# A change to a kernel

A Trainium2 kernel in raw Bass. Each change is traced through the code before it is run; then its result is given, and at the end why.

## The inputs

From the reference program:

~~~python
D_MODEL = 1024
BATCH = 1
SEQ = 1024
DEPTH = 1
D_MIX = D_MODEL
D_A = D_MIX // 2
D_B = D_MIX - D_A
HEAD_DIM = 64
N_GROUPS_A = D_A // HEAD_DIM
N_GROUPS_B = D_B // HEAD_DIM
K_SHORT = 3
K_CONFORMER = 31
K_FFN = 3
D_FF = 2816
D_IN = 3 * D_A + 2 * D_B
RMS_EPS = 1e-6
LN_EPS = 1e-5
DEPTH_2 = 2
N_A = DEPTH_2 // 2
N_B = DEPTH_2 - N_A
EXPAND = 2
A_WIDTH = EXPAND * D_MODEL
POOL_WINDOWS = (2, 4, 8, 16)
N_POOL_GROUPS = len(POOL_WINDOWS)
GROUP_WIDTH = A_WIDTH // N_POOL_GROUPS
N_HEADS = D_MODEL // HEAD_DIM
N_KV_HEADS = max(1, N_HEADS // 8)
GQA_GROUPS = N_HEADS // N_KV_HEADS
B_WIDTH = N_HEADS * HEAD_DIM
WINDOW = 128
BLOCK = 128
N_BUCKETS = 32
MAX_DISTANCE = 128
EPS = 1e-6
NEG_INF = -1e30
_drawn_inputs = setup_inputs
def setup_inputs(seed=0):
    out = dict(first_inputs(seed))
    for name, value in second_inputs(seed + 1).items():
        if name != "x":
            out[name + "_2"] = value
    return out
def setup_inputs(seed=0):
    import zlib
    import numpy as np
    out = dict(_drawn_inputs(seed))
    spreads = {}
    factors = {'conv_b_b': 4.085,
     'ln_b_b': 7.492,
     'norm_g_2': 4.152,
     'ada_b_2': 3.799,
     'a_scale_2': 3.038,
     'kv_norm_g_2': 8.0,
     'kv_ada_b_2': 8.0,
     'b_sinks_2': 64.0,
     'rel_bias_2': 3.25}
    for name, (base, spread) in spreads.items():
        noise = np.random.default_rng([zlib.crc32(name.encode()), seed]).standard_normal(out[name].shape)
        drawn = base * np.exp(spread * noise) if base else spread * noise
        out[name] = __import__('jax').numpy.asarray(drawn.astype(out[name].dtype))
    for name, factor in factors.items():
        out[name] = (out[name] * factor).astype(out[name].dtype)
    return out
~~~

## The kernel

This version passes the check below. Parts that the changes do not touch are left out, as marked.

~~~python
import math
from contextlib import ExitStack
import concourse.bass as bass
from concourse import mybir
P = 128
D = 1024
S = 1024
HALF = S // 2
KT = D // P
DM = 512
MT = DM // P
DFF = 2816
# ... lines 13 to 16 left out
HEADS, HD = 16, 64
BLOCK = 128
NB = S // BLOCK
BUCKETS, MAX_DISTANCE = 32, 128
NEG = -1e30
RLEN = 384
# ... lines 23 to 25 left out
                  ("ln_b", MT), ("ffn_g", KT), ("conv_ffn", 3 * FT), ("fin1_g", KT), ("norm2_g", 2 * KT),
                  ("ada_b", 64), ("a_scale", 16), ("kv_g", KT), ("fin2_g", KT)):
    VEC[_name] = _at
    _at += _n
# ... lines 30 to 36 stand in the diff
SLAB_PLACE = [2 * p + h for p in PAIR_PLACES for h in (0, 1)]
SLAB_PLACE += [4, 5]
SLAB_PLACE += [2 * p + h for p in (0, 1, 2, 1, 2, 1, 2, 0, 1, 2, 0, 1) for h in (0, 1)]
SLABS_USED = len(SLAB_PLACE)
NSLAB = SLABS_USED + 1
FFN_SLAB, POOL_SLAB, ATT_SLAB = 28, 94, 150
# ... lines 43 to 48 left out
ATT_TILE = POOL_TILE + 56 * GROUPS
Q_TILE = ATT_TILE + 4
Z_TILE = Q_TILE + 16
# ... lines 52 to 62 left out
    for _ in range(4):
        products(2)
    products(12, False)
    for _ in range(4):
        down()
    products(2)
    for _ in range(FFN_LOOPS - 1):
        products(2), products(2), down()
    products(2), products(2), products(2, False), down(), down()
    for _ in range(GROUPS):
# ... lines 73 to 88 left out
def refill_after(g, per=0, times=1):
    need = []
    for i in range(times):
        at = g + (per[0] * i if per else 0)
# ... lines 93 to 100 left out
def build(nc, x_in, vec_in, slab_in, ada_in, c_in, rel_in, sink_in, row_scratch, skew_scratch, out):
    f32, f32r = mybir.dt.float32, mybir.dt.float32r
    ACT, ALU, AX = mybir.ActivationFunctionType, mybir.AluOpType, mybir.AxisListType
    root = ExitStack()
    with root:
        def sb(scope, name, shape, dt=f32):
            return scope.enter_context(nc.sbuf_tensor(name, shape, dt))
        def sem(name):
            return root.enter_context(nc.semaphore(name))
        vec = sb(root, "vec", [P, NVEC])
        ones = sb(root, "ones", [P, P])
        mods = sb(root, "mods", [P, NADA])
        gains = sb(root, "gains", [P, 3 * KT])
        ada_sum = sb(root, "ada_sum", [P, 6])
        inv_count = sb(root, "inv_count", [P, 16])
        eps = sb(root, "eps", [P, 3])
        zero = sb(root, "zero", [P, 1])
        scrap = sb(root, "scrap", [P, 1])
        sinks = sb(root, "sinks", [P, HEADS])
        neg_top = sb(root, "neg_top", [P, 4, 4])
        total = sb(root, "total", [P, 4, 4])
# ... lines 122 to 128 stand in the diff
        WH = [sb(root, f"w_hi{n}", [P, 1024], f32r) for n in range(6)]
        WL = [sb(root, f"w_lo{n}", [P, 1024], f32r) for n in range(6)]
        RAW = [sb(root, f"w_raw{n}", [P, 1024]) for n in range(2)]
        with ExitStack() as s:
# ... lines 133 to 135 left out
            rel = sb(s, "rel", [HEADS, BUCKETS])
            by_distance = sb(s, "by_distance", [HEADS, RLEN])
# ... lines 138 to 140 left out
        with ExitStack() as s:
            FYH = sb(s, "ffn_y_hi", [P, 3, S], f32r)
            FYL = sb(s, "ffn_y_lo", [P, 3, S], f32r)
            ADA = sb(s, "ada_raw", [P, 6, 1024])
            c_act = sb(s, "c_act", [P, D])
            SUM_PLAIN = ADA[:, 5, :]
        with ExitStack() as s:
# ... lines 148 to 152 left out
            T = [sb(s, f"temp{n}", [P, 1044]) for n in range(3)]
        with ExitStack() as s:
            Q = sb(s, "q_then_o", [P, KT, S])
            KD = [sb(s, f"keys{n}", [P, S]) for n in range(2)]
            with ExitStack() as s2:
                BIAS = sb(s2, "bias", [P, 8, 2 * BLOCK])
                PB = [sb(s2, f"probs{n}", [P, 4, 2 * BLOCK + 1]) for n in range(4)]
                ZR = [sb(s2, "gate_raw", [P, S]), KD[0]]
            AYH = sb(s, "att_y_hi", [P, 2, S], f32r)
            AYL = sb(s, "att_y_lo", [P, 2, S], f32r)
            AZ = sb(s, "att_gate", [P, 2, S])
# ... lines 164 to 169 stand in the diff
        vec_ready = sem("vec_ready")
        x_ready = [sem(f"x_ready{n}") for n in range(8)]
        rel_ready, sink_ready = sem("rel_ready"), sem("sink_ready")
        setup_done = sem("setup_done")
        distance_blank, distance_done, rows_out, skew_out = (
            sem(n) for n in ("distance_blank", "distance_done", "rows_out", "skew_out"))
        bias_ready = [sem(f"bias_ready{n}") for n in range(4)]
        raw_ready = [sem(f"raw_ready{n}") for n in range(2)]
        keys_ready = sem("keys_ready")
        w_hi_done, slab_ready = sem("w_hi_done"), sem("slab_ready")
        tiles = sem("tiles")
        act_read, dve_read = sem("act_read"), sem("dve_read")
# ... lines 182 to 208 left out
        scored, top_done, exp_done, inv_done, normed, turned, turned_hi, turned_split, mixed, o_read = (
            sem(n) for n in ("scored", "top_done", "exp_done", "inv_done", "normed", "turned",
                             "turned_hi", "turned_split", "mixed", "o_read"))
        sink_negated, sink_set, az_ready = sem("sink_negated"), sem("sink_set"), sem("az_ready")
        mixed_copied = sem("mixed_copied")
        az_done, ay_hi, ay_lo, out_done = sem("az_done"), sem("ay_hi"), sem("ay_lo"), sem("out_done")
        def hs(half):
            return slice(HALF * half, HALF * half + HALF)
        def body(t, half=None):
# ... lines 218 to 221 left out
        SUMS_BEFORE = {MIX: 0, FFN: 1, POOL: 2, FIN1: 3, KV: 4, FIN2: 5}
# ... lines 223 to 228 left out
        def quarter(q):
# ... lines 230 to 237 left out
        LN_ORDER = [(half, 2 * pair + e) for pair in range(MT // 2) for half in range(2) for e in range(2)]
        def first_chunk(u):
            return 1 if (u % 16) // 2 == 0 else 0
        def chunks(u, chunk=0):
            return sum(2 - first_chunk(w) for w in range(u)) + max(0, chunk - first_chunk(u))
# ... lines 243 to 250 left out
        def piece(n, m):
            if (n, m) in POOL_LOWS:
                at = HALF * (pool_lows(n, m) % 2)
                if n in (KV, ATT):
                    return PB[3][:, :, :].rearrange("p a b -> p (a b)")[:, 4 + at:4 + at + HALF]
                return T[1][:, 16 + at:16 + at + HALF]
            return bank[6 + m % 2]
        def values(n, group):
            return bank[4 + n].rearrange("p (b c) -> p b c", b=4)[:, :, HD * group:HD * group + HD]
        def mixed_part(side, part):
# ... lines 261 to 270 stand in the diff
            return 2 * STATS_BEFORE[n] + half + 1
        def gain(n, k):
            if n == FFN:
                return v("ffn_g", k)
# ... lines 275 to 278 left out
            at = KT * {POOL: 0, KV: 1, ATT: 2}[n] + k
            return gains[:, at:at + 1]
        def shift(n, k):
            if n not in (POOL, KV, ATT):
                return None
            at = {POOL: SHIFT0, KV: SHIFTKV, ATT: SHIFT1}[n] + k
            return mods[:, at:at + 1]
        block = root.enter_context(nc.Block())
        @block.sync
        def _(sp):
# ... lines 289 to 309 left out
            for n in range(2):
                if n:
                    sp.wait_ge(keys_ready, 16)
                keys = slab_in[ATT_SLAB + n, :, :].rearrange("p (k c) -> p k c", k=KT)[:, :, HD * n:HD * n + HD]
# ... lines 314 to 327 left out
        def _(gp):
            gp.wait_ge(setup_done, 1)
            def split(g, at, place, refill):
                if at >= 6:
                    gp.wait_ge(tiles, refill)
# ... lines 333 to 355 left out
            def sums(n, free=None, first=0, last=16):
# ... lines 357 to 359 left out
                for m in range(first, last):
                    half, k = divmod(m, 8)
                    dst = sum_place(n, half)
# ... lines 363 to 406 left out
            for j in range(MT):
# ... lines 408 to 410 left out
                for half in range(2):
                    gp.wait_ge(act_read, 16 + 6 * j + 3 + half)
                    scale_value(T[1], half)
                    gp.wait_ge(value_scaled, values_scaled[0])
                    nc.gpsimd.tensor_tensor(body(T[2], half), body(T[0], half), body(T[1], half), ALU.mult
                                            ).then_inc(prod_done, 1)
                for n in range(2):
                    gp.wait_ge(tap_made, 3 * j + n + 2)
                    nc.gpsimd.tensor_tensor(body(T[0]), body(T[0]), body(T[1]), ALU.add).then_inc(tap_added, 1)
# ... lines 420 to 423 left out
                for half in range(2):
                    gp.wait_ge(act_read, 16 + 6 * j + 5 + half)
                    scale_value(T[1], half)
                    gp.wait_ge(value_scaled, values_scaled[0])
                    y = body(T[0], half)
                    nc.gpsimd.tensor_tensor(y, y, body(T[1], half), ALU.mult).then_inc(my_done, 1)
                if j == MT - 1:
                    lows(24, 25)
                for half in range(2):
                    gp.wait_ge(my_hi, 2 * j + half + 1)
                    nc.gpsimd.tensor_tensor(MYL[j // 2][:, j % 2, hs(half)], body(T[0], half),
                                            MYH[j // 2][:, j % 2, hs(half)].bitcast(f32), ALU.subtract).then_inc(my_lo, 1)
# ... lines 436 to 453 left out
            gp.wait_ge(p_done, 2)
# ... lines 455 to 458 left out
            with gp.Fori(0, GROUPS - 1) as i:
# ... lines 460 to 471 left out
            lows(ATT_SLAB + 5, ATT_SLAB + 6)
            piece_low(ATT, 10)
            piece_low(ATT, 13)
            lows(ATT_SLAB + 6, ATT_SLAB + 8)
# ... lines 476 to 499 stand in the diff
            straight(ATT_SLAB + 15, ATT_SLAB + 16)
            gp.wait_ge(mixed, 32)
            straight(ATT_SLAB + 16, SLABS_USED)
            sums(FIN2, (az_done, 8), last=8)
            for q in range(2):
                for e in range(1, (8, 5)[q]):
                    gp.wait_ge(square_done, 16 * SUMS_BEFORE[FIN2] + 8 + 8 * q + e + 1)
                    if e > 1:
                        gp.wait_ge(sum_done, quarter_sums(q, e - 1))
                    nc.gpsimd.tensor_tensor(quarter_sum(q), quarter_square(8 * q) if e == 1 else quarter_sum(q),
                                            quarter_square(8 * q + e), ALU.add).then_inc(sum_done, 1)
        @block.tensor
        def _(pe):
            def products(dst, terms):
                for n, (wh, wl, xh, xl) in enumerate(terms):
                    nc.tensor.matmul(dst, wh, xh, start=n == 0, stop=False)
                    nc.tensor.matmul(dst, wh, xl, start=False, stop=False)
                    last = nc.tensor.matmul(dst, wl, xh, start=False, stop=n == len(terms) - 1)
# ... lines 518 to 521 left out
            def columns(dst, terms):
                for b in range(4):
                    for n, (summed, weight) in enumerate(terms):
                        last = nc.tensor.matmul(dst[:, b:b + 1], summed[:, P * b:P * b + P], weight[:, 0:1],
# ... lines 526 to 535 left out
            def slab_tile(t, place, half, at=None):
# ... lines 537 to 540 left out
                products(bank[t % 4] if at is None else at, terms).then_inc(tiles, 1)
# ... lines 542 to 547 left out
            def gated_pair(t, g, norm, before=()):
                pe.wait_ge(slab_ready, g + 2)
                place = SLAB_PLACE[g]
                for half in range(2):
                    for reader, count in before:
                        pe.wait_ge(reader, count - 2 + 2 * half)
                    for k in range(KT):
# ... lines 555 to 565 left out
                        for n in range(2):
                            dst, wh, wl = bank[(t + 2 * half + n) % 4], WH[place + n][:, cols], WL[place + n][:, cols]
# ... lines 568 to 649 left out
            def ffn_pairs(i):
                t, g, a, d = FFN_TILE + 4 + 24 * i, FFN_SLAB + 2 + 6 * i, 44 + 8 * i, 64 + 16 * i
                at = FFN_SLAB + 2
# ... lines 653 to 683 left out
            def pool_turn(i, first_turn=False, last_turn=False):
# ... lines 685 to 725 left out
                def down(n, j, first):
                    pe.wait_ge(slab_ready, g + n + 2)
                    place = SLAB_PLACE[POOL_SLAB + n]
                    for m in range(16):
# ... lines 730 to 736 left out
                        if first and m < 4:
                            pe.wait_ge(act_read, a + 16 - 3 + m)
# ... lines 739 to 741 left out
                        products(bank[(j + m) % 4], [(WH[place + r][:, cols], WL[place + r][:, cols],
                                                      GYH[:, r, hs(half)], GYL[:, r, hs(half)])
                                                     for r in range(2)]).then_inc(tiles, 1)
# ... lines 745 to 757 left out
            gated_pair(Q_TILE, ATT_SLAB + 2, ATT, [(act_read, 196)])
# ... lines 759 to 761 left out
            for b in range(NB):
                last = nc.tensor.transpose(bank[4 + b // 4][:, P * (b % 4):P * (b % 4) + P],
                                           VT[:, P * b:P * b + P], ident[:, :])
# ... lines 765 to 768 left out
            def second_gate(j):
                pe.wait_ge(slab_ready, ATT_SLAB + 12 + j // 2 + 1)
                pe.wait_ge(top_done, 4 * (31 + j // 2))
                slab_tile(Z_TILE + 4 + j, SLAB_PLACE[ATT_SLAB + 12] + j // 2, j % 2, at=bank[4 + j])
            def gate_step(n):
                tile, k = divmod(n, KT)
                e, half = divmod(tile, 2)
                if k == 0:
                    pe.wait_ge(slab_ready, ATT_SLAB + 10 + e + 1)
                    pe.wait_ge(act_read, 212 + tile)
                cols = slice(P * k, P * k + P)
                place = SLAB_PLACE[ATT_SLAB + 10] + e
                wh, wl, xh, xl = WH[place][:, cols], WL[place][:, cols], HH[:, k, hs(half)], HL[:, k, hs(half)]
                nc.tensor.matmul(bank[3], wh, xh, start=k == 0, stop=False)
                nc.tensor.matmul(bank[3], wh, xl, start=False, stop=False)
# ... lines 784 to 817 stand in the diff
                for part in range(2):
                    for chunk in range(first_chunk(u), 2):
                        if part:
                            pe.wait_ge(turned_split, chunks(u, chunk + 1))
                        last = nc.tensor.matmul(bank[2], V[group][:, blk - 1 + chunk, :], PT[part][:, chunk, :],
                                                start=(part, chunk) == (0, first_chunk(u)), stop=(part, chunk) == (1, 1))
                last.then_inc(mixed, 1)
            for u in range(32 + 4):
                if u < 32:
                    scores(u)
# ... lines 828 to 836 left out
                if 3 <= u < 35:
                    if u == 3:
                        pe.wait_ge(act_read, 212)
                    turn(u - 3)
            pe.wait_ge(turned_split, chunks(32))
            pe.wait_ge(act_read, 216)
# ... lines 843 to 847 left out
            for is_down in (1, 0, 1, 0):
                if is_down:
                    pe.wait_ge(ay_lo, 2 * done + 2)
# ... lines 851 to 866 left out
            for j in range(40):
                half, n, e = min(j // 16, 1), 1 if j > 23 else j // 8 % 2, j % 8
                if j in (0, 8):
                    pe.wait_ge(ay_lo, 6 + 2 * n)
# ... lines 871 to 880 left out
                yh, yl = ((AYH, AYL), (HH, HL))[n]
                tokens = hs(half) if j < 24 else quarter((j - 24) // 8)
                dst = bank[(t + j) % 4] if j < 24 else bank[(t + j) % 4][:, 0:256]
# ... lines 884 to 896 left out
        def _(act):
# ... lines 898 to 906 left out
            def square(n, m):
                half, k = divmod(m, 8)
                at = 14 * SUMS_BEFORE[n] + 7 * half
# ... lines 910 to 954 left out
            def read_tile(t, dst, func=ACT.Copy, scale=1.0):
                count, b = t if isinstance(t, tuple) else (t, t % 4)
                act.wait_ge(tiles, count + 1)
                nc.scalar.activation(dst, bank[b], func, scale=scale).then_inc(act_read, 1)
# ... lines 959 to 961 left out
            def plain(m):
# ... lines 963 to 965 left out
                nc.scalar.activation(HH[:, k, hs(half)], X[:, k, hs(half)], ACT.Identity, bias=zero[:, :],
                                     scale=v("mix_g", k)).then_inc(plain_hi, 1)
# ... lines 968 to 1013 left out
            def tap(j, n):
                nc.scalar.activation(body(T[min(n, 1)]), T[2][:, 15 + n:15 + n + S], ACT.Identity, bias=zero[:, :],
                                     scale=v("conv_a", 3 * j + n)).then_inc(tap_made, 1)
# ... lines 1017 to 1051 left out
            for half in range(2):
                act.wait_ge(ln_var, half + 1)
                nc.scalar.activation(stat_col[:, half, :], bank[4 + half][:, 0:4], ACT.Sqrt, bias=eps[:, 1:2],
                                     scale=1.0 / DM).then_inc(ln_root, 1)
# ... lines 1056 to 1130 left out
            def pool_turn(g, first_turn=False):
# ... lines 1132 to 1137 left out
                for n in range(4):
                    for half in range(2):
                        act.wait_ge(p_done, 4 * g + n + 1)
                        at = n + 2 * half if first_turn and n < 2 else 2 * n + half
                        read_tile((t + at, at % 4), body(T[0], half))
                    if first_turn and n == 1:
                        nc.scalar.copy(PH[:, 0, :], body(T[1])).then_inc(p_hi, 1)
# ... lines 1145 to 1150 left out
                    act.wait_ge(tiles, t - 16)
# ... lines 1152 to 1154 left out
                    nc.scalar.copy(PH[:, n, :], body(T[1])).then_inc(p_hi, 1)
# ... lines 1156 to 1164 left out
                def y_his(first, base, free):
                    act.wait_ge(tiles, free)
                    for m, (e, half) in enumerate(((0, 0), (1, 0), (0, 1), (1, 1))):
                        act.wait_ge(dve_read, base + m + 1)
                        nc.scalar.copy(GYH[:, e, hs(half)], body(T[1 + e], half)).then_inc(gy_hi, 1)
                y_his(0, d, t)
                for n in range(2):
                    act.wait_ge(dve_read, d + 4)
                    for half in range(2):
                        read_tile((t + 16 + 2 * n + half, (2 * n + half) % 4), SZ[:, n, hs(half)], ACT.Silu)
# ... lines 1175 to 1182 left out
            def key_copy(half, m):
                if m == 4:
                    read_tile(t + 2 * half + 1, VT[:, hs(half)])
                    return
                n, side = divmod(m, 2)
                ins = nc.scalar.copy(KD[n][HD * side:HD * side + HD, hs(half)],
                                     bank[(t + 2 * half) % 4][HD * n:HD * n + HD, :])
                if m == 3:
                    ins.then_inc(act_read, 1)
            def between_keys(m):
                if m == 7:
                    weight_his(ATT_SLAB + 2, ATT_SLAB + 4)
                if m == 10:
                    act.wait_ge(tiles, t + 2)
# ... lines 1197 to 1206 stand in the diff
                hi(ATT, m)
                if m in (1, 4):
                    weight_his(ATT_SLAB + 4 + m // 4, ATT_SLAB + 5 + m // 4)
# ... lines 1210 to 1223 stand in the diff
                act.wait_ge(v_turned, n + 1)
                for group in range(2):
# ... lines 1226 to 1232 stand in the diff
                if u >= 4:
                    w = u - 4
                    act.wait_ge(mixed, w + 1)
                    for side in range(2):
                        nc.scalar.copy(mixed_place(w, side), mixed_part(side, 1)).then_inc(mixed_copied, 1)
                if 3 <= u < 35:
                    w = u - 3
                    for chunk in range(first_chunk(w), 2):
# ... lines 1241 to 1251 stand in the diff
                if u == 32:
                    act.wait_ge(act_read, 216)
                    for e in range(2):
                        nc.scalar.activation(ZR[e][:, :], ZR[e][:, :], ACT.Silu).then_inc(az_ready, 1)
# ... lines 1256 to 1265 stand in the diff
                for e in range(2):
                    act.wait_ge(az_done, 2 * n - 1 + e)
                    for half in range(2):
                        m = 2 * e + half
                        read_tile((t + m, 4 + m if n == 1 else (t + m) % 4), AZ[:, e, hs(half)], ACT.Silu)
# ... lines 1271 to 1277 stand in the diff
            for m in range(8):
                act.wait_ge(dve_read, 432 + 8 + m + 1)
                square(FIN2, m)
            mean_root(FIN2, 0)
            def quarter_root(q):
                act.wait_ge(stat_done, 2 * STATS_BEFORE[FIN2] + 2 + q)
                nc.scalar.activation(stat_col[:, 1, 2 * q:2 * q + 2], psum[:, 6:8, 0] if q else bank[5][:, 0:2], ACT.Sqrt,
                                     bias=eps[:, 0:1], scale=1.0 / D).then_inc(root_done, 1)
            for i in range(16):
                q, e = divmod(i, 8)
                act.wait_ge(dve_read, 432 + 24 + i + 1)
                act.wait_ge(sum_done, quarter_sums((i - 4) // 8, (i - 4) % 8) if i > 3 else quarter_sums(-1, 7))
                nc.scalar.activation(quarter_square(i), X[:, e, quarter(q)], ACT.Square).then_inc(square_done, 1)
# ... lines 1291 to 1294 left out
        def _(dve):
            steps = [0]
            def step(ins):
                steps[0] += 1
                ins.then_inc(dve_step, 1)
# ... lines 1300 to 1303 left out
            def scaled(n, m):
# ... lines 1305 to 1312 left out
                nc.vector.scalar_tensor_tensor(piece(n, m), X[:, k, hs(half)], gain(n, k), bank[4 + half],
                                               ALU.mult, ALU.mult).then_inc(norm_done, 1)
            def low(n, m):
# ... lines 1316 to 1320 left out
                if shift(n, k) is None:
                    ins = nc.vector.tensor_tensor(HL[:, k, hs(half)], src, HH[:, k, hs(half)].bitcast(f32), ALU.subtract)
                else:
                    ins = nc.vector.scalar_tensor_tensor(HL[:, k, hs(half)], src, shift(n, k),
                                                         HH[:, k, hs(half)].bitcast(f32), ALU.add, ALU.subtract)
                ins.then_inc(lo_done, 1)
# ... lines 1327 to 1352 left out
            def add_down(t, b0, d, gate=None, behind=None):
                dve.wait_ge(dve_read, d)
                for j in range(16):
# ... lines 1356 to 1359 left out
                    if gate is None:
                        ins = nc.vector.tensor_tensor(part, src, part, ALU.add)
                    else:
                        ins = nc.vector.scalar_tensor_tensor(part, src, mods[:, gate + e:gate + e + 1], part,
# ... lines 1364 to 1393 left out
            def first_sum(m):
# ... lines 1395 to 1400 left out
                dst = body(T[2], half)
# ... lines 1402 to 1426 left out
            def conv_taps(first, last):
                for n in range(first, last):
# ... lines 1429 to 1431 left out
                    window = u[:, 1 + tap:1 + tap + S]
# ... lines 1433 to 1486 left out
            def ln_add(half, j):
                dst = body(T[2], half)
# ... lines 1489 to 1527 left out
            def ffn_conv(f, a, first_step, taps, free=True, last=False):
# ... lines 1529 to 1531 left out
                ins = nc.vector.tensor_scalar(ACC, T[0][:, 15:15 + S], taps(0), None, ALU.mult)
                ins.then_inc(dve_step, 1)
                dve.wait_ge(dve_step, first_step + 1)
                ins = nc.vector.scalar_tensor_tensor(ACC, T[0][:, 16:16 + S], taps(1), ACC, ALU.mult, ALU.add)
# ... lines 1536 to 1550 left out
            def ada_products(turn, at, count):
                dve.wait_ge(ada_loaded, 16 * turn + 16)
                dve.wait_ge(ada_read, turn + 1)
                for n in range(count):
                    ins = nc.vector.tensor_tensor_reduce(out=ADA[:, n, :], in0=ADA[:, n, :], in1=c_act[:, :], scale=1.0,
# ... lines 1556 to 1596 left out
            def last_low(half):
                dve.wait_ge(f_hi, FT + half)
                nc.vector.tensor_tensor(FYL[:, 2, hs(half)], bank[6 + half], FYH[:, 2, hs(half)].bitcast(f32),
                                        ALU.subtract).then_inc(f_lo, 1)
# ... lines 1601 to 1608 left out
            for g in range(GROUPS):
                w = POOL_WINDOWS[g]
                t, a, d = POOL_TILE + 56 * g, 128 + 16 * g, 240 + 40 * g
                for n in range(4):
                    dve.wait_ge(act_read, a + 2 * n + 2)
# ... lines 1614 to 1619 left out
                    for m in range(g + 1):
                        dst = order[m]
# ... lines 1622 to 1629 left out
                    nc.vector.tensor_tensor(T[1][:, 16:16 + edge], T[1][:, 16:16 + edge], T[0][:, 16:16 + edge],
                                            ALU.subtract).then_inc(p_done, 1)
# ... lines 1632 to 1637 left out
                def group_y(first, t0, gates_read, d0):
                    for half in range(2):
                        for e in range(2):
                            m = 2 * half + e
                            dve.wait_ge(tiles, t0 + m + 1)
                            dve.wait_ge(act_read, gates_read)
                            nc.vector.scalar_tensor_tensor(body(T[1 + e], half), bank[m], v("a_scale", 4 * g + first + e),
                                                           SZ[:, e, hs(half)], ALU.mult, ALU.mult).then_inc(dve_read, 1)
                        for e in range(2):
                            m = 2 * half + e
                            dve.wait_ge(gy_hi, 8 * g + 2 * first + m + 1)
                            nc.vector.tensor_tensor(GYL[:, e, hs(half)], body(T[1 + e], half),
                                                    GYH[:, e, hs(half)].bitcast(f32), ALU.subtract).then_inc(gy_lo, 1)
# ... lines 1651 to 1656 left out
                group_y(2, t + 36, a + 16, d + 20)
                if g == GROUPS - 1:
                    dve.wait_ge(gy_lo, 8 * GROUPS)
                add_down(t + 40, 0, d + 24, GATE0,
# ... lines 1661 to 1666 stand in the diff
                    nc.vector.tensor_tensor(V[group][:, 4 * n:4 * n + 4, HD:2 * HD], values(n, group),
                                            V[group][:, 4 * n:4 * n + 4, 0:HD].bitcast(f32), ALU.subtract
# ... lines 1669 to 1689 stand in the diff
                    dve.wait_ge(mixed_copied, 2 * w + side + 1)
                    dst = mixed_place(w, side)
                    ins = nc.vector.tensor_tensor(dst, mixed_part(side, 0), dst, ALU.add)
                ins.then_inc(o_read, 1)
            def gated(n):
                for e in range(2):
                    if n == 0:
                        dve.wait_ge(az_ready, e + 1)
                        dve.wait_ge(o_read, 16)
# ... lines 1699 to 1711 stand in the diff
                if u == 35:
                    gated_lo(0)
                if 1 <= u < 33:
                    r = (u - 1) % 4
                    dve.wait_ge(exp_done, u)
                    nc.vector.reciprocal(total[:, r, :], total[:, r, :]).then_inc(inv_done, 1)
# ... lines 1718 to 1721 left out
                if 3 <= u < 35:
                    w = u - 3
                    for chunk in range(first_chunk(w), 2):
                        dve.wait_ge(turned_hi, chunks(w, chunk + 1))
                        nc.vector.tensor_tensor(PT[1][:, chunk, :], bank[chunk], PT[0][:, chunk, :].bitcast(f32),
                                                ALU.subtract).then_inc(turned_split, 1)
# ... lines 1728 to 1746 left out
            for j in range(40):
# ... lines 1748 to 1750 left out
                dve.wait_ge(tiles, first + j + 1)
                part = X[:, e, hs(half) if j < 24 else quarter((j - 24) // 8)]
                src = bank[(first + j) % 4] if j < 24 else bank[(first + j) % 4][:, 0:256]
                nc.vector.scalar_tensor_tensor(part, src, mods[:, GATE1 + e:GATE1 + e + 1], part,
                                               ALU.mult, ALU.add).then_inc(dve_read, 1)
# ... lines 1756 to 1768 left out
def kernel(x, norm_mix_g, w_in, conv_a_w, conv_b_w, conv_b_b, ln_b_g, ln_b_b, w_out, norm_ffn_g, w_gate, w_up,
# ... lines 1770 to 1839 left out
    skew_scratch = nc.dram_tensor("skew_scratch", (HEADS, P, RLEN), f32, kind="Internal").ap()
# ... lines 1841 to 1844 left out
~~~

## The check

Each version is built for the chip and then run in the instruction-level simulator with its race detector on. The run must end, and the outputs must be finite and agree with the reference within bounds. A version can fail by a data race, a semaphore race, a deadlock, NaN or inf, wrong values, a read of memory that it has not written, or a refusal by the build. The simulator fills memory that was never written with NaN and refuses most reads of bytes that still belong to an earlier tile.

## Change 1, to the kernel above

~~~diff
--- before.py
+++ after.py
@@ -30,7 +30,8 @@
 NVEC = _at
 NADA = 64
 SHIFT0, SCALE0, GATE0, SHIFT1, SCALE1, GATE1, SHIFTKV, SCALEKV = 0, 8, 16, 24, 32, 40, 48, 56
-HEAD_ORDER = [4 * q + o for q in range(HEADS // 4) for o in (0, 2, 1, 3)]
+HEAD_ORDER = [2 * (4 * g + 2 * (n % 2) + b) + n // 2 for g in range(2) for n in range(4) for b in range(2)]
+WINDOW = 192
 PAIR_PLACES = ([n % 3 for n in range(14)]
                + [2] + [0, 1, 2] * 10 + [0, 1]
                + [2, 0, 1, 2, 0, 1, 0] * GROUPS)
@@ -122,7 +123,8 @@
         ident = sb(root, "ident", [P, P])
         stat_col = sb(root, "stat_column", [P, 2, 4])
         gain_sq = sb(root, "fin1_gain_squared", [P, KT])
-        sb(root, "lead_in", [P, 88])
+        sink_rows = sb(root, "sink_rows", [P, HEADS // 2])
+        sb(root, "lead_in", [P, 80])
         X = sb(root, "stream", [P, KT, S])
         HH = sb(root, "norm_hi", [P, KT, S], f32r)
         HL = sb(root, "norm_lo", [P, KT, S], f32r)
@@ -164,6 +166,7 @@
         V = [w[:, :].rearrange("p (b c) -> p b c", b=NB) for w in (WH[0], WL[0])]
         PT = [w[:, :].rearrange("p (k h q) -> p k (h q)", k=2, h=4) for w in (WH[1], WL[1])]
         VT = ZR[0]
+        QP = Q[:, :, :].rearrange("p (n b) c -> p n (b c)", b=2)
         psum = root.enter_context(nc.psum_tensor("psum", [P, 8, 512], f32))
         bank = [psum[:, n, :] for n in range(8)]
         ACC = psum[:, 6:8, :].rearrange("p a b -> p (a b)")
@@ -261,10 +264,23 @@
             cols = slice(2 * BLOCK * side, 2 * BLOCK * side + 2 * BLOCK)
             return bank[2][HD * part:HD * part + HD, cols].rearrange("p (a b) -> p a b", a=2)
         def mixed_place(w, side):
-            group, rest = divmod(w, 16)
-            blk, quarter = divmod(rest, 2)
-            tile = 4 * group + 2 * quarter
-            return Q[HD * side:HD * side + HD, tile:tile + 2, BLOCK * blk:BLOCK * blk + BLOCK]
+            group, sub = divmod(w, 16)
+            return QP[HD * side:HD * side + HD, 2 * group:2 * group + 2, BLOCK * sub:BLOCK * sub + BLOCK]
+        def query_tile(tile, half=None):
+            pair = QP[:, tile // 2, :].rearrange("p (s b q) -> p s b q", b=2, q=HD)
+            return pair[:, :, tile % 2, :] if half is None else pair[:, 8 * half:8 * half + 8, tile % 2, :]
+        def by_window(row):
+            return row.rearrange("p (s q) -> p s q", q=HD)
+        def hidden(u):
+            return max(0, 2 - u % 16) * HD
+        def window_at(u):
+            return HD if u % 2 else 1
+        def sink_at(u):
+            return slice(2 * BLOCK, 2 * BLOCK + 1) if u % 2 else slice(hidden(u), hidden(u) + 1)
+        def window(u):
+            return slice(window_at(u) + hidden(u), window_at(u) + WINDOW)
+        def window_and_sink(u):
+            return slice(HD + hidden(u), 2 * BLOCK + 1) if u % 2 else slice(hidden(u), 1 + WINDOW)
         def stat_bank(n, half):
             return bank[(6 if n == FIN1 else 4) + half]
         def spreads(n, half):
@@ -476,24 +492,26 @@
             straight(ATT_SLAB + 8, ATT_SLAB + 9)
             straight(ATT_SLAB + 9, ATT_SLAB + 10)
             gp.wait_ge(lo_done, dve_lows(ATT, 15))
-            gp.wait_ge(sink_ready, 16)
-            nc.gpsimd.tensor_tensor(sinks[:, :], zero[:, :].to_broadcast([P, HEADS]), sinks[:, :], ALU.subtract
-                                    ).then_inc(sink_negated, 1)
-            gp.wait_ge(sink_negated, 1)
+            for r in range(4):
+                nc.gpsimd.memset(PB[r][:, :, 0:HD] if r % 2 else PB[r][:, :, 1 + WINDOW:], 0.0)
+            gp.wait_ge(sink_negated, 2)
             def set_sinks(u):
-                heads = sinks[:, 8 * (u // 16) + 4 * (u % 2):8 * (u // 16) + 4 * (u % 2) + 4]
-                nc.gpsimd.tensor_tensor(PB[u % 4][:, :, 2 * BLOCK:], heads.unsqueeze(2),
+                heads = sink_rows[:, 4 * (u // 16):4 * (u // 16) + 4]
+                nc.gpsimd.tensor_tensor(PB[u % 4][:, :, sink_at(u)], heads.unsqueeze(2),
                                         zero[:, :].unsqueeze(2).to_broadcast([P, 4, 1]), ALU.add).then_inc(sink_set, 1)
             for u in range(4):
                 set_sinks(u)
             for u in range(32):
-                lo = BLOCK if (u % 16) // 2 == 0 else 0
                 gp.wait_ge(inv_done, u + 1)
-                if u + 4 < 32:
+                if u + 4 < 32 and u + 4 != 16:
                     set_sinks(u + 4)
-                nc.gpsimd.tensor_tensor(PB[u % 4][:, :, lo:2 * BLOCK], PB[u % 4][:, :, lo:2 * BLOCK],
-                                        total[:, u % 4, :].unsqueeze(2).to_broadcast([P, 4, 2 * BLOCK - lo]),
+                probs = PB[u % 4][:, :, window(u)]
+                nc.gpsimd.tensor_tensor(probs, probs,
+                                        total[:, u % 4, :].unsqueeze(2).to_broadcast([P, 4, WINDOW - hidden(u)]),
                                         ALU.mult).then_inc(normed, 1)
+                if u == 14:
+                    gp.wait_ge(turned, chunks(13))
+                    set_sinks(16)
                 if u in (1, 6, 12, 18, 24):
                     g = ATT_SLAB + {1: 10, 6: 11, 12: 12, 18: 13, 24: 14}[u]
                     straight(g, g + 1)
@@ -784,34 +802,33 @@
                 last = nc.tensor.matmul(bank[3], wl, xh, start=False, stop=k == KT - 1)
                 if k == KT - 1:
                     last.then_inc(tiles, 1)
-            def quad(u):
-                group, rest = divmod(u, 16)
-                blk, quarter = divmod(rest, 2)
-                return group, blk, 4 * group + 2 * quarter
             def scores(u):
-                group, blk, q_tile = quad(u)
+                group, sub = divmod(u, 16)
                 if u >= 2:
                     pe.wait_ge(top_done, 4 * (u - 1))
-                lo = BLOCK if blk == 0 else 0
-                keys = slice(BLOCK * blk - BLOCK + lo, BLOCK * blk + BLOCK)
+                lo = hidden(u)
+                keys = slice(HD * sub - BLOCK + lo, HD * sub + HD)
                 for pos in range(4):
                     rows = slice(HD * (pos // 2), HD * (pos // 2) + HD)
                     dst = bank[4 + 2 * (u % 2) + pos // 2]
-                    last = nc.tensor.matmul(dst[:, 256 * (pos % 2) + lo:256 * (pos % 2) + 256],
-                                            Q[rows, q_tile + pos % 2, BLOCK * blk:BLOCK * blk + BLOCK],
+                    last = nc.tensor.matmul(dst[:, 256 * (pos % 2) + lo:256 * (pos % 2) + WINDOW],
+                                            QP[rows, 2 * group + pos % 2, BLOCK * sub:BLOCK * sub + BLOCK],
                                             KD[group][rows, keys], start=True, stop=True)
                 last.then_inc(scored, 1)
             def turn(u):
                 pe.wait_ge(normed, u + 1)
+                at = 1 - u % 2
                 for chunk in range(first_chunk(u), 2):
                     if u:
                         pe.wait_ge(turned_split, chunks(u - 1, chunk + 1))
                     for pos in range(4):
                         last = nc.tensor.transpose(bank[chunk][:, P * pos:P * pos + P],
-                                                   PB[u % 4][:, pos, BLOCK * chunk:BLOCK * chunk + BLOCK], ident[:, :])
+                                                   PB[u % 4][:, pos, at + BLOCK * chunk:at + BLOCK * chunk + BLOCK],
+                                                   ident[:, :])
                     last.then_inc(turned, 1)
             def mix_values(u):
-                group, blk, _ = quad(u)
+                group, rest = divmod(u, 16)
+                blk = rest // 2
                 pe.wait_ge(turned_hi, chunks(u + 1))
                 if u >= 1:
                     pe.wait_ge(o_read, u)
@@ -1197,10 +1214,15 @@
                 if 10 <= m < 15:
                     key_copy(0, m - 10)
             norm_after_down(KV, 384, between_keys)
+            def read_query(t, tile, half):
+                act.wait_ge(tiles, t + 1)
+                nc.scalar.activation(query_tile(tile, half), by_window(bank[t % 4]), ACT.Copy, scale=HD ** -0.5
+                                     ).then_inc(act_read, 1)
             def load_bias(n):
-                act.dma_start(BIAS[:, 4 * (n % 2):4 * (n % 2) + 4, :],
-                              bass.AP(skew_scratch.tensor, skew_scratch.offset + 4 * n * RLEN * P + BLOCK - 1,
-                                      [[RLEN - 1, P], [RLEN * P, 4], [1, 2 * BLOCK]])).then_inc(bias_ready[n], 16)
+                group, b = divmod(n, 2)
+                act.dma_start(BIAS[HD * b:HD * b + HD, 4 * group:4 * group + 4, 0:WINDOW],
+                              bass.AP(skew_scratch.tensor, skew_scratch.offset + (8 * group + b) * RLEN * P + BLOCK - 1,
+                                      [[RLEN - 1, HD], [2 * RLEN * P, 4], [1, WINDOW]])).then_inc(bias_ready[n], 16)
             for m in range(16):
                 if m == 8:
                     act.wait_ge(tiles, t + 4)
@@ -1210,14 +1232,14 @@
                 if 8 <= m < 13:
                     key_copy(1, m - 8)
             act.wait_ge(skew_out, 16)
-            load_bias(0)
-            load_bias(1)
+            for n in range(4):
+                load_bias(n)
             t = Q_TILE
             for n in range(4):
                 for j, (e, half) in enumerate([(0, 0), (1, 0), (0, 1), (1, 1)] if n == 0 else
                                               [(0, 0), (0, 1), (1, 0), (1, 1)]):
                     if n < 3:
-                        read_tile(t + 4 * n + j, Q[:, 2 * n + e, hs(half)], scale=HD ** -0.5)
+                        read_query(t + 4 * n + j, 2 * n + e, half)
                     if n == 0 and j % 2:
                         weight_his(ATT_SLAB + 6 + j // 2, ATT_SLAB + 7 + j // 2)
             for n in range(2):
@@ -1226,7 +1248,7 @@
                     nc.scalar.copy(V[group][:, 4 * n:4 * n + 4, 0:HD], values(n, group)).then_inc(v_hi, 1)
             for u in range(32 + 4):
                 if u < 4:
-                    read_tile(Q_TILE + 12 + u, Q[:, 6 + u // 2, hs(u % 2)], scale=HD ** -0.5)
+                    read_query(Q_TILE + 12 + u, 6 + u // 2, u % 2)
                 if u in (7, 15, 23, 31):
                     n = (7, 15, 23, 31).index(u)
                     read_tile((Z_TILE + n, 3), ZR[n // 2][:, hs(n % 2)])
@@ -1241,11 +1263,11 @@
                         act.wait_ge(turned, chunks(w, chunk + 1))
                         nc.scalar.copy(PT[0][:, chunk, :], bank[chunk]).then_inc(turned_hi, 1)
                 if u < 32:
-                    lo = BLOCK if (u % 16) // 2 == 0 else 0
-                    act.wait_ge(sink_set, u + 1)
+                    act.wait_ge(sink_set, 19 if u == 16 else u + 1)
                     for pos in range(4):
                         act.wait_ge(top_done, 4 * u + pos + 1)
-                        ins = nc.scalar.activation(PB[u % 4][:, pos, lo:], PB[u % 4][:, pos, lo:], ACT.Exp,
+                        probs = PB[u % 4][:, pos, window_and_sink(u)]
+                        ins = nc.scalar.activation(probs, probs, ACT.Exp,
                                                    bias=neg_top[:, u % 4, pos:pos + 1], scale=-1.0,
                                                    accum_out=total[:, u % 4, pos:pos + 1])
                     ins.then_inc(exp_done, 1)
@@ -1256,10 +1278,7 @@
                 if u == 33:
                     for e in range(2):
                         act.wait_ge(az_done, e + 1)
-                        nc.scalar.copy(AYH[:, e, :], Q[:, e, :]).then_inc(ay_hi, 1)
-                if u in (14, 15):
-                    act.wait_ge(top_done, 4 * u + 4)
-                    load_bias(u - 12)
+                        nc.scalar.copy(by_window(AYH[:, e, :]), query_tile(e)).then_inc(ay_hi, 1)
             act.wait_ge(o_read, 32)
             t = Z_TILE + 4
             for n in range(1, 4):
@@ -1271,7 +1290,7 @@
                 act.wait_ge(tiles, Z_TILE + (48 if n == 3 else 8 + 16 + 20 * (n - 1)))
                 for e in range(2):
                     act.wait_ge(az_done, 2 * n + e + 1)
-                    nc.scalar.copy((HH if n == 3 else AYH)[:, e, :], Q[:, 2 * n + e, :]).then_inc(ay_hi, 1)
+                    nc.scalar.copy(by_window((HH if n == 3 else AYH)[:, e, :]), query_tile(2 * n + e)).then_inc(ay_hi, 1)
                 t += 20
             act.wait_ge(az_done, 8)
             load_roots()
@@ -1661,6 +1680,11 @@
                          behind=(lambda j: apply_early(KV, j)) if g == GROUPS - 1 else None)
             apply(KV, 16 - STAT_AT[KV])
             apply(ATT)
+            dve.wait_ge(sink_ready, 16)
+            for b in range(2):
+                rows = slice(HD * b, HD * b + HD)
+                nc.vector.tensor_scalar(sink_rows[rows, :], sinks[rows, :].rearrange("p (n b) -> p n b", b=2)[:, :, b],
+                                        -1.0, None, ALU.mult).then_inc(sink_negated, 1)
             for n in range(2):
                 for group in range(2):
                     dve.wait_ge(v_hi, 2 * n + 2)
@@ -1669,21 +1693,21 @@
                                             ).then_inc(v_split, 1)
             def soften(u):
                 group, rest = divmod(u, 16)
-                blk, quarter = divmod(rest, 2)
-                r, lo = u % 4, BLOCK if blk == 0 else 0
-                if rest < 2:
-                    dve.wait_ge(bias_ready[2 * group + quarter], 16)
+                r, lo = u % 4, hidden(u)
+                if rest == 0:
+                    for b in range(2):
+                        dve.wait_ge(bias_ready[2 * group + b], 16)
                 dve.wait_ge(scored, u + 1)
                 if u >= 4:
                     dve.wait_ge(turned, chunks(u - 3))
                 if u == 0:
-                    dve.wait_ge(sink_negated, 1)
+                    dve.wait_ge(sink_negated, 2)
                 for pos in range(4):
-                    head = 8 * group + 4 * quarter + pos
-                    scores = bank[4 + 2 * (u % 2) + pos // 2][:, 256 * (pos % 2) + lo:256 * (pos % 2) + 256]
-                    nc.vector.tensor_tensor_reduce(out=PB[r][:, pos, lo:2 * BLOCK], in0=scores,
-                                                   in1=BIAS[:, 4 * quarter + pos, lo:], scale=-1.0,
-                                                   scalar=sinks[:, head:head + 1], op0=ALU.add, op1=ALU.min,
+                    at = 4 * group + pos
+                    scores = bank[4 + 2 * (u % 2) + pos // 2][:, 256 * (pos % 2) + lo:256 * (pos % 2) + WINDOW]
+                    nc.vector.tensor_tensor_reduce(out=PB[r][:, pos, window(u)], in0=scores,
+                                                   in1=BIAS[:, at, lo:WINDOW], scale=-1.0,
+                                                   scalar=sink_rows[:, at:at + 1], op0=ALU.add, op1=ALU.min,
                                                    accum_out=neg_top[:, r, pos:pos + 1]).then_inc(top_done, 1)
             def keep_mixed(w):
                 for side in range(2):
@@ -1699,13 +1723,14 @@
                     else:
                         dve.wait_ge(act_read, 212 + 4 * n + 2 * e + 2)
                     z = ZR[e][:, :] if n == 0 else AZ[:, e, :]
-                    nc.vector.tensor_tensor(Q[:, 2 * n + e, :], Q[:, 2 * n + e, :], z, ALU.mult).then_inc(az_done, 1)
+                    nc.vector.tensor_tensor(query_tile(2 * n + e), query_tile(2 * n + e), by_window(z), ALU.mult
+                                            ).then_inc(az_done, 1)
             def gated_lo(n):
                 for e in range(2):
                     dve.wait_ge(ay_hi, 2 * n + e + 1)
                     yh, yl = (HH, HL) if n == 3 else (AYH, AYL)
-                    nc.vector.tensor_tensor(yl[:, e, :], Q[:, 2 * n + e, :], yh[:, e, :].bitcast(f32), ALU.subtract
-                                            ).then_inc(ay_lo, 1)
+                    nc.vector.tensor_tensor(by_window(yl[:, e, :]), query_tile(2 * n + e),
+                                            by_window(yh[:, e, :].bitcast(f32)), ALU.subtract).then_inc(ay_lo, 1)
             for u in range(32 + 4):
                 if u < 32:
                     soften(u)
~~~

### Trace

1. Hunks in order.
 - `HEAD_ORDER` is rebuilt and `WINDOW = 192` is added.
 - `sink_rows` [P, 8] is added; `lead_in` shrinks from 88 to 80 columns.
 - `QP` is a view of `Q`.
 - `mixed_place` changes, and `query_tile`, `by_window`, `hidden`, `window`, `sink_at` and `window_and_sink` are added.
 - GpSimd: four PB memsets, `sink_negated` to 2, `set_sinks` moved for unit 16, and a new `turned` wait.
 - PE: `scores`, `turn` and `mix_values` use 64-query units (banks 0, 1, 2, 4 to 7).
 - ACT: `read_query`, four `load_bias` calls up front, the `sink_set` wait, the exp range and the AYH/HH copies.
 - DVE: `sink_rows` is made, and `soften`, `gated` and `gated_lo` change.

2. Do heads and layout agree? `query_tile(tile)` puts tile t in pair t//2, at columns 128s + 64(t%2) + q. Unit (group, sub), `pos`, reads `QP[rows, 2 * group + pos % 2, BLOCK * sub:...]` on rows of side pos//2. Columns 64b..64b+63 are then tile 2(2·group + pos%2) + b, head 2·tile + pos//2. `HEAD_ORDER[8g+2n+b]` is 2(4g+2(n%2)+b)+n//2, the same with n = pos. Group 0 gives 0,2,4,6,1,3,5,7, a permutation. The host lines that apply it are left out; the old list matched the old positions the same way.

3. Bias. `load_bias(n)` starts at head position 8·group+b and steps by two positions, four times, into rows 64b. The element for query q and column c is skew column 127 − q + c, which is 255 − distance when distance = q − c + 128. Keys start at 64·sub − 128 and queries at 64·sub, so the distance is right. The largest column is 127 + 191 = 318 < 384. The shapes are [64, 4, 192] on both sides. Distances of 128 and above, or negative, were also read through this row in the old form.

4. Could the early loads of n = 2, 3 overwrite BIAS in use? The slots are 4·group..+4, so group 1 uses 4 to 7. The old `load_bias(1)` wrote slots 4 to 7 at this same point, and nothing rewrites them later. `soften` waits both semaphores of a group at `rest == 0` (u = 0 and 16). Each DMA has its own semaphore. Closed.

5. Columns of PB.
 - u=0: hidden 128, keys 0:64, window 129:193, sink 128, turn chunk 1 reads 129:257.
 - u=1: hidden 64, keys 0:128, window 128:256, sink 256, turn reads 128:256.
 - u=2: keys 0:192, window 1:193, sink 0, turn reads 1:129 and 129:257 against V blocks 0 and 1.
 - u=3: keys 64:256, window 64:256, turn reads 0:128 and 128:256, again blocks 0 and 1.
 - u=31: sub 15, keys 832:1024, V blocks 6 and 7.

 Key 64 of u=3 lands at row 64 of chunk 0, which is right. Padding 193:257 (even) and 0:64 (odd) is zero by the memsets, and slot parity equals unit parity. Do later writes spoil the padding? The windows and sinks listed never enter it.

6. Are the memsets ordered against the transposes? They precede the multiply on GpSimd, which increments `normed`, and `turn` waits `normed`. Each Q7 core takes its share of instructions in order, and completion needs all eight cores, as the Trainium skill says in its GPSIMD reference. A completed multiply therefore covers the memset. The memsets do not overlap the sink columns (128 or 0 against 193:257; 256 against 0:64). PB[3] also held pieces of ATT. The memsets follow `piece_low(ATT, 13)` on the same queue and the wait `dve_lows(ATT, 15)`. The old sink write at flat columns 256, 513, 770 and 1027 touched both halves of that piece area after the same wait. A core that reads its partitions first then writes those same partitions, and the `w_hi_done` wait inside `straight`, behind `piece_low(ATT, 13)`, shows that piece complete before the memsets.

7. Sink for unit 16: column 128 of PB[0] lies inside unit 12's window 1:193. Does it overwrite unit 12's live probabilities? Iteration 12 skips it (`u + 4 != 16`). Iteration 14 waits `turned, chunks(13)`, meaning units 0 to 12 are turned, then writes. `soften(16)` writes 129:193 only. Closed by that wait. Other even sinks, unit 0's apart (column 128, outside the 129:257 that its turn reads), sit at column 0, which no turn of an even unit reads. Odd sinks sit at 256, outside 0:256. `inv_done` shows that the prior exp has read the column.

8. Counts of `sink_set`: units 0 to 3 give 4, and iterations 0 to 11 give 16 (unit 15). Iteration 13 gives 17 (unit 17). Iteration 14 gives 18 (unit 18), then 19 (unit 16). Iteration 15 gives 20 (unit 19). ACT waits 19 for u=16, 18 for u=17, 19 for u=18 and 20 for u=19, and each covers its sink.

9. Does the new wait close a cycle? GpSimd iteration 14 needs `inv_done` 15 (exp 14), and its own `normed` 15 is issued before the wait. `chunks(13)` needs `turn(12)` in PE trip 15. That needs `normed` 13 and the splits of unit 11, which DVE makes in trip 14 after ACT's trip 14. None of these needs ACT's trip 16 exp. `soften(16)` needs turned `chunks(13)` too, and again nothing later. ACT trip 16 first wants `mixed` 13 and `turned` of unit 13, reached with `normed` 14. No cycle.

10. Sink values. DVE waits `sink_ready` 16 and negates `sinks` viewed (n b) into rows 64b, so column 4g+pos on partition half b is head position 8g+2pos+b. Two increments feed `sink_negated`; GpSimd and `soften(0)` both wait 2. DVE makes them before v_split and does not depend on set sinks. Closed. SBUF growth is 8 columns added, 8 removed.

11. Are queries present at `scores(0)`, which now needs tiles 0 to 3 instead of 0 and 1? ACT copies tiles 0 to 5 before its `v_hi` copies out of banks 4 and 5. `scores(0)` writes banks 4 and 5, so it must follow the V reads; that PE wait is in left-out lines. ACT is strict FIFO, so waiting on those reads covers the tiles. Group 1 starts at u=16, after `pe.wait_ge(act_read, 212)` at u=3; 196 plus 16 query copies is 212.

12. PSUM: each score matmul writes 192 − lo columns within its 256 slot, all with start=True and no accumulation, and `soften` reads exactly that range. Row sides go to separate banks. Columns 192:256 are unread.

13. Outputs. `mixed_place(w, side)` writes the unit's own query columns, and only `scores(w)` read them, earlier. `mixed_part` side and a match pos//2 and pos%2. `query_tile(2n+e)` lies in pair n: pairs 0 and 1 belong to group 0, and `gated(0)` waits `o_read` 16. Shapes are [P,16,64] on all operands; `read_query` has [P,8,64]. AYH overlays BIAS, but ACT writes it at u=33, after exp 31 waited `top_done` 128. AYL overlays PB[0] and most of PB[1], and is written at DVE trip 35, after unit 31's split.

14. Names: `window` in `conv_taps` is a local of that function and does not hide the new helper in `soften`. `quad` has no printed caller left. WAR on `total` and `neg_top` is unchanged.

15. No fault follows from the printed lines. The riskiest access is `set_sinks(16)` into column 128 of a live slot, closed by `gp.wait_ge(turned, chunks(13))` and ACT's wait for 19. The remaining risk is the unprinted PE wait before `scores(0)`. The forecast is a pass.

Verdict before the run: it passes the check (chance of passing: 87 in 100).

### Result

The version passed the check. It also gave the right result on a Trainium2 chip.

## Why change 1 passed

A near version failed with a data race:

~~~text
RaceCondition: Serialization hazard (Pool instruction with Q7 core 4 reading SBUF partitions 64-79 then Pool instruction with Q7 core 0 reading SBUF partitions 64-79): the earlier instruction is Pool instruction #355 and engine Pool is only synchronized with Pool instructions through #354 when the current instruction issues; two Q7 cores both reading, or both writing, the same 16 SBUF partitions at the same time can corrupt data and hang the Pool engine (seen on trn2 hardware). Make the Pool engine wait for the earlier instruction's completion before it issues the current one.
Earlier instruction:
[cut]
~~~

From that version to this one:

~~~diff
--- before.py
+++ after.py
@@ -493,10 +493,4 @@
             straight(ATT_SLAB + 9, ATT_SLAB + 10)
             gp.wait_ge(lo_done, dve_lows(ATT, 15))
-            gp.wait_ge(sink_ready, 16)
-            for b in range(2):
-                rows = slice(HD * b, HD * b + HD)
-                heads = sinks[rows, :].rearrange("p (n b) -> p n b", b=2)[:, :, b]
-                nc.gpsimd.tensor_tensor(sink_rows[rows, :], zero[rows, :].to_broadcast([HD, HEADS // 2]), heads, ALU.subtract
-                                        ).then_inc(sink_negated, 1)
             for r in range(4):
                 nc.gpsimd.memset(PB[r][:, :, 0:HD] if r % 2 else PB[r][:, :, 1 + WINDOW:], 0.0)
@@ -1687,4 +1681,9 @@
             apply(KV, 16 - STAT_AT[KV])
             apply(ATT)
+            dve.wait_ge(sink_ready, 16)
+            for b in range(2):
+                rows = slice(HD * b, HD * b + HD)
+                nc.vector.tensor_scalar(sink_rows[rows, :], sinks[rows, :].rearrange("p (n b) -> p n b", b=2)[:, :, b],
+                                        -1.0, None, ALU.mult).then_inc(sink_negated, 1)
             for n in range(2):
                 for group in range(2):
~~~

The half-split of the sinks is where it could most easily have broken. Both versions need `sink_rows` filled separately for partitions 0-63 and 64-127. The near version did this on Pool, with operands `zero[rows, :]` and `sinks[rows, :]`. For `b = 1` they start at partition 64, so Q7 core 0 reads partitions 64-79. A Pool instruction starting at partition 0 and reaching past partition 63 has core 4 read them.

The message reports exactly that pair: core 4, then core 0, with Pool synchronized only through #354 while #355 is still open. The `b = 0` operands end at partition 63, so the earlier instruction is likely a full-height one in front of the loop, such as one of `straight(ATT_SLAB + 9, ATT_SLAB + 10)`. The message is cut before naming it. The Pool waits on `lo_done` and `sink_ready` do not wait for that instruction.

The passing version makes the two halves with `nc.vector.tensor_scalar(sink_rows[rows, :], ...)`, which uses no Q7 core, and hands them over with `gp.wait_ge(sink_negated, 2)`. The printed Pool memsets, `set_sinks` and multiplies cover partitions from 0, so each core keeps its own 16. The deciding rule comes from the message: two Q7 cores must not both read, or both write, the same 16 partitions at once. The chip run of this version was right; the near version on a chip is not run.

The trace in hindsight. Step 10 checked the halves' values and the count of 2, but never asked why the negation sits on DVE. Step 6 came closest, with "A core that reads its partitions first then writes those same partitions", yet it did not test an operand starting at partition 64. The recount of step 8 holds: 16 sinks after iteration 11, 17 after iteration 13, 19 after iteration 14. Step 7's column 128 lies inside unit 12's window 1:193, and `chunks(13)` protects it. Step 11 rested on a left-out PE wait before `scores(0)`, and step 2 on left-out host lines for the head order; the pass settles both for the simulator, and the right chip result supports them there.

To carry over. When a Pool instruction is split over partition halves, recount which Q7 core serves each 16 partitions from the operand's start, and check for a completion wait against earlier Pool instructions touching the same partitions with another start.
